# A change to a kernel

A Trainium2 kernel in raw Bass. Each change is traced through the code before it is run; then its result is given, and at the end why.

## The inputs

From the reference program:

~~~python
D_MODEL = 1024
BATCH = 1
SEQ = 1024
DEPTH = 1
DEC_BATCH = 8
DEC_SEQ = 16
PAST_LEN = 512
CHUNK = 64
N_MEM = 256
FOX_HEAD_DIM = 64
FOX_HEADS = D_MODEL // 128
FOX_WIDTH = FOX_HEADS * FOX_HEAD_DIM
POOL_WINDOWS = (2, 4, 8, 16)
POOL_GROUPS = 4
POOL_WIDTH = D_MODEL // 2
POOL_GROUP_DIM = POOL_WIDTH // POOL_GROUPS
POOL_HIST = 15
MEM_HEADS = 4
MEM_WIDTH = D_MODEL // 2
MEM_HEAD_DIM = MEM_WIDTH // MEM_HEADS
N_BRANCH = 3
D_FF = 4 * D_MODEL
Q_BLOCK = 128
EPS = 1e-6
FORGET_BIAS = 2.0
SPLIT_SIZES = (FOX_WIDTH, FOX_WIDTH, FOX_WIDTH, FOX_HEADS, POOL_WIDTH, MEM_WIDTH, N_BRANCH * D_MODEL)
IN_DIM = 3 * FOX_WIDTH + FOX_HEADS + POOL_WIDTH + MEM_WIDTH + N_BRANCH * D_MODEL
kernel_name = 'fox_pool_memory_hybrid_stream_step'
_drawn_inputs = setup_inputs
def setup_inputs(seed: int = 0) -> dict:
    key = jax.random.key(seed)
    ks = jax.random.split(key, 24)
    def nrm(k, shape, scale=1.0):
        return scale * jax.random.normal(k, shape, jnp.float32)
    D = D_MODEL
    return {
        'x_prompt': nrm(ks[0], (BATCH, SEQ, D)),
        'x_sample': nrm(ks[1], (DEC_BATCH, DEC_SEQ, D)),
        'mem_prompt': nrm(ks[2], (BATCH, N_MEM, D)),
        'cache_fox_k': nrm(ks[3], (DEPTH, DEC_BATCH, PAST_LEN, FOX_HEADS, FOX_HEAD_DIM)),
        'cache_fox_v': nrm(ks[4], (DEPTH, DEC_BATCH, PAST_LEN, FOX_HEADS, FOX_HEAD_DIM)),
        'cache_fox_logf': jax.nn.log_sigmoid(FORGET_BIAS + nrm(ks[5], (DEPTH, DEC_BATCH, PAST_LEN, FOX_HEADS), 0.5)),
        'cache_pool': nrm(ks[6], (DEPTH, DEC_BATCH, POOL_HIST, POOL_WIDTH)),
        'cache_mem_k': nrm(ks[7], (DEPTH, DEC_BATCH, N_MEM, MEM_HEADS, MEM_HEAD_DIM)),
        'cache_mem_v': nrm(ks[8], (DEPTH, DEC_BATCH, N_MEM, MEM_HEADS, MEM_HEAD_DIM)),
        'g_attn': 1.0 + nrm(ks[9], (DEPTH, D), 0.1),
        'w_in': nrm(ks[10], (DEPTH, D, IN_DIM), D ** -0.5),
        'b_f': FORGET_BIAS + nrm(ks[11], (DEPTH, FOX_HEADS), 0.1),
        'w_pool': nrm(ks[12], (DEPTH, POOL_GROUPS, POOL_GROUP_DIM, POOL_GROUP_DIM), POOL_GROUP_DIM ** -0.5),
        's_pool': 1.0 + nrm(ks[13], (DEPTH, POOL_WIDTH), 0.1),
        'g_mem': 1.0 + nrm(ks[14], (DEPTH, D), 0.1),
        'w_mkv': nrm(ks[15], (DEPTH, D, 2 * MEM_WIDTH), D ** -0.5),
        'w_br_fox': nrm(ks[16], (DEPTH, FOX_WIDTH, D), FOX_WIDTH ** -0.5),
        'w_br_pool': nrm(ks[17], (DEPTH, POOL_WIDTH, D), POOL_WIDTH ** -0.5),
        'w_br_mem': nrm(ks[18], (DEPTH, MEM_WIDTH, D), MEM_WIDTH ** -0.5),
        'w_out': nrm(ks[19], (DEPTH, D, D), D ** -0.5),
        'g_mlp': 1.0 + nrm(ks[20], (DEPTH, D), 0.1),
        'w_up': nrm(ks[21], (DEPTH, D, D_FF), D ** -0.5),
        'w_down': nrm(ks[22], (DEPTH, D_FF, D), D_FF ** -0.5),
        'g_final': 1.0 + nrm(ks[23], (D,), 0.1),
    }
def setup_inputs(seed=0):
    import zlib
    import numpy as np
    out = dict(_drawn_inputs(seed))
    spreads = {}
    factors = {}
    for name, (base, spread) in spreads.items():
        noise = np.random.default_rng([zlib.crc32(name.encode()), seed]).standard_normal(out[name].shape)
        drawn = base * np.exp(spread * noise) if base else spread * noise
        out[name] = __import__('jax').numpy.asarray(drawn.astype(out[name].dtype))
    for name, factor in factors.items():
        out[name] = (out[name] * factor).astype(out[name].dtype)
    return out
~~~

## The kernel

This version passes the check below. Parts that the changes do not touch are left out, as marked.

~~~python
from contextlib import ExitStack
from dataclasses import dataclass
import concourse.bass as bass
from concourse import mybir
ALU = mybir.AluOpType
ACT = mybir.ActivationFunctionType
F32 = mybir.dt.float32
F32R = mybir.dt.float32r
AX_X = mybir.AxisListType.X
P = 128
BIG = 2.0 ** 127
EPS = 1e-6
COMBOS = ((0, 0), (0, 1), (1, 0))
# ... lines 14 to 23 left out
def encoder_program(nc, x_prompt, x_sample, mem_prompt, cache_fox_k, cache_fox_v, cache_fox_logf, cache_pool,
# ... lines 25 to 29 left out
    SEQ = x_prompt.shape[1]
    NB, NQ = x_sample.shape[0], x_sample.shape[1]
    PAST = cache_fox_k.shape[2]
    FH, FD = cache_fox_k.shape[3], cache_fox_k.shape[4]
    MH, MD = cache_mem_k.shape[3], cache_mem_k.shape[4]
    NMEM = mem_prompt.shape[1]
# ... lines 36 to 39 left out
    KT = D // P
    BT = FW // P
    QT = SEQ // P
    NT = QT + 1
    T = NT * P
    TB = T // 3
    MT = NMEM // P
    ST = PAST // P
# ... lines 48 to 50 left out
    assert NB * NQ == P and FH * NQ == P and FW == PW == MH * MD == 512 and T == 3 * TB and SEQ == 1024
    C_F = 3 * FW
    C_U = C_F + FH
    C_QM = C_U + PW
# ... lines 55 to 60 stand in the diff
    wbr = [rows(w_br_fox), rows(w_br_pool), rows(w_br_mem)]
    xp_rows = x_prompt.rearrange("a (t p) d -> p (a t) d", p=P)
    xs_rows = x_sample.rearrange("b q d -> (b q) d")
# ... lines 64 to 67 left out
    vs_out = new_fox_v_s.rearrange("l b q h d -> (l b q) (h d)")
    mk_out = new_mem_k_p.rearrange("l a (t p) h d -> p (l a t) (h d)", p=P)
    mv_out = new_mem_v_p.rearrange("l a (t p) h d -> p (l a t) (h d)", p=P)
    negc_p = nc.dram_tensor("negc_prompt", (FH // 2, 2 * SEQ), F32, kind="Internal").ap()
# ... lines 72 to 80 left out
    def add(kind, i, j=0, src=None, kt=KT, blocks=3, halves=None, hi=0, c=-1):
        last = plan[-1] if plan else None
# ... lines 83 to 126 left out
    for it in range(NCH + 1):
# ... lines 128 to 137 left out
    at = {(s.kind, s.i, s.j): s for s in plan}
# ... lines 139 to 178 left out
    with ExitStack() as ctx:
        def sem(name):
            return ctx.enter_context(nc.semaphore(name))
        ps = ctx.enter_context(nc.psum_tensor("ps", [P, 8, 512], F32))
# ... lines 183 to 185 left out
        def tensor(name, shape, at, dt=F32):
            size = 4
            for n in shape[1:]:
                size *= n
            assert at % 32 == 0 and at + size <= SIZE, (name, at, size)
            return nc.alloc_sbuf_tensor_at(name, shape, dt, offset=BASE + at)
        def parts(name, shape, at):
            size = 4
            for n in shape[1:]:
                size *= n
            return [tensor(f"{name}_hi", shape, at, F32R), tensor(f"{name}_lo", shape, at + size, F32R)]
        A_AT, X_AT, W_AT = 0, 8 * KT * T, 8 * KT * T + 8 * BT * T
        C_AT = W_AT + 6 * 4 * KT * P
        A = parts("act", [P, KT, T], A_AT)
        X = parts("branch", [P, BT, T], X_AT)
        x_raw = tensor("branch_raw", [P, BT, T], X_AT + 4 * BT * T)
        w_raw = [tensor(f"w_raw{k}", [P, KT, P], W_AT + 4096 * k) for k in range(2)]
        W = [parts(f"w{k}", [P, KT, P], W_AT + 8192 + 8192 * k) for k in range(2)]
        ident = tensor("ident", [P, P], C_AT)
        kept = [tensor(f"negc_kept{k}", [P, P], C_AT + 512 + 512 * k) for k in range(2)]
        mask_new = tensor("mask_new", [P, NQ], C_AT + 1600)
        eps_t = tensor("eps_t", [P, 1], C_AT + 1664)
        s_col = tensor("s_col", [P, BT], C_AT + 1696)
        g_col = tensor("g_col", [P, KT], C_AT + 1728)
        cnt_col = tensor("cnt_col", [P, 16], C_AT + 1760)
# ... lines 211 to 216 stand in the diff
        x_in = [tensor(f"x_in{k}", [P, D], R_AT + 4096 * k) for k in range(4)]
        xs = [tensor(f"xs{k}", [P, D], R_AT + 16384 + 4096 * k) for k in range(3)]
        x_sq = tensor("x_sq", [P, D], R_AT + 28672)
        g_x = tensor("g_x", [P, D], R_AT + 32768)
        g_m = tensor("g_m", [P, D], R_AT + 36864)
        ME = [tensor(f"memn_{x}", [P, KT, NMEM], X_AT + 4 * T * (2 + BT * n), F32R) for n, x in enumerate(("hi", "lo"))]
        f_x, f_e, f_nl = [tensor(f"f_{n}", [FH, T], R2_AT + 4608 * k) for k, n in enumerate(("x", "e", "nl"))]
        f_zero = tensor("f_zero", [NB * FH, SEQ], R2_AT + 13824)
        f_c = tensor("f_c", [FH, SEQ], R2_AT + 17920)
# ... lines 226 to 247 left out
        fk = tensor("fox_k", [P, 2, SEQ], R2_AT + 16384, F32R)
# ... lines 249 to 254 left out
        kst = [tensor(f"kst{k}", [P, NMEM], R2_AT + 32768 + 1024 * k) for k in range(2)]
        QS = parts("qs", [P, BT, P], R3_AT + 5120)
        KS = parts("ks", [P, BT, P], R3_AT + 9216)
# ... lines 258 to 267 stand in the diff
        mv = parts("mem_v", [P, MT, 512], R_AT + 16384)
        mq_raw = [tensor(f"mem_q_raw{k}", [P, SEQ], R_AT + 24576 + 4096 * k) for k in range(2)]
        mq = [parts(f"mem_q{k}", [P, SEQ], R_AT + 32768 + 8192 * k) for k in range(2)]
        mp = [tensor(f"mem_p{k}", [P, NMEM], R_AT + (49152 + 1024 * k if k < 2 else 71680)) for k in range(3)]
        mpt = parts("mem_pt", [P, MT, 2 * P], R_AT + 51200)
        mo = [tensor(f"mem_o{k}", [P, SEQ], R_AT + 55296 + 4096 * k) for k in range(2)]
        mqs_raw = tensor("mqs_raw", [P, BT, P], R_AT + 63488)
# ... lines 275 to 281 stand in the diff
        gate1 = tensor("gate1", [P, T], R3_AT + 1536)
        gate2 = tensor("gate2", [P, T], R_AT + 4 * 7 * T)
        prod1 = [tensor(f"prod1{k}", [P, TB], R3_AT + 6144 + 1536 * k) for k in range(2)]
        prev = [tensor(f"prev{k}", [P, TB], R3_AT + 9216 + 1536 * k) for k in range(3)]
        M = parts("merge", [P, KT, T], R_AT)
        H = tensor("h", [P, KT, T], X_AT)
        E_AT = R_AT + 8 * KT * T
# ... lines 289 to 291 left out
        ones = tensor("ones", [P, P], E_AT + 16896)
# ... lines 293 to 314 left out
        fs = group("forget", "log", "turned", "tok", "cache_in", "new_in",
                   "cache_turned", "ext", "c", "cs", "c_stored", "stored", "b_in", "made")
        po = group("pool", "hist_in", "w_in", "w_hi", "w_lo", "hist_t", "clear", "u", "tail_t", "tail", "step",
                   "pooled", "d_hi", "d_lo", "stored", "mix", "mix_hi", "mix_lo")
        LOG = {n: i + 1 for i, n in enumerate(("sum", "neg", "exp", "plus", "ln", "logf", "neg_logf"))}
        tok_full = sem("tok_full")
        tok_stored = [sem(f"tok_stored{k}") for k in range(NTOK)]
        kst_stored = sem("kst_stored")
        at_s = group("at", "s_over", "s_read", "negmax", "exp", "recip", "p_ready", "t_over", "pt_hi", "pt_lo",
# ... lines 324 to 330 stand in the diff
        me = group("mem", "in", "hi", "lo", "q_in0", "q_in1", "q_hi", "q_lo")
        xr = group("refill", "in", "hi", "lo")
        ou = group("out", "xtok_in0", "xtok_in1", "turned", "x", "hg_hi", "hg_lo", "sq", "acc", "summed",
                   "rooted", "rstd")
        ff = group("ffn", "a", "hi", "lo")
        fin = group("fin", "turned", "h", "sq", "part", "root", "recip", "y")
        y_stored = [sem(f"y_stored{k}") for k in range(3)]
        lw = group("w_last", "in", "hi", "lo")
# ... lines 339 to 373 left out
        def split_hi(act, c):
# ... lines 375 to 380 left out
            nc.scalar.activation(W[c % 2][0][:, 0:kt, :], w_raw[c % 2][:, 0:kt, :], ACT.Copy).then_inc(w_hi, 1)
        def forget_hi(act):
            act.wait_ge(raw_full[0], 16)
            act.wait_ge(consts_made, 2)
            nc.scalar.activation(W[0][0][:, :, 0:FH], w_raw[0][:, :, 0:FH], ACT.Copy).then_inc(w_hi, 1)
        def forget_lo(dve):
            dve.wait_ge(w_hi, 1)
            nc.vector.tensor_tensor(W[0][0][:, :, F_LO:F_LO + FH], w_raw[0][:, :, 0:FH],
                                    W[0][0][:, :, 0:FH].bitcast(F32), ALU.subtract).then_inc(w_lo, 1)
        def split_lo(dve, c):
# ... lines 391 to 394 left out
            nc.vector.tensor_tensor(W[c % 2][1][:, 0:kt, :], w_raw[c % 2][:, 0:kt, :],
                                    W[c % 2][0][:, 0:kt, :].bitcast(F32), ALU.subtract).then_inc(w_lo, 1)
# ... lines 397 to 405 left out
        def place(u):
            c = query_tile(u) % 2 if u < UNITS else u % 2
            return slice(c * P, (c + 1) * P)
        def col(group_of, u):
            return group_of[u % 4]
        def turned_rows():
# ... lines 412 to 418 stand in the diff
            return u[:, 16 + SEQ:UW].rearrange("p (b t) -> p b t", b=NB)
        def mix_bank(n):
            return ps[:, (0, 1, 4)[n % 3], 0:TB]
        def norm_tile(t):
            if t < NT:
                return A, slice(t * P, (t + 1) * P), g_x, (xp_rows[:, t, :] if t < QT else xs_rows)
            return ME, slice((t - NT) * P, (t - NT + 1) * P), g_m, mem_rows[:, t - NT, :]
# ... lines 426 to 452 left out
        def _(sp):
# ... lines 454 to 479 left out
            sp.wait_ge(xn["turned"], NT + MT)
            sp.dma_start(p_hist[:], cache_pool.rearrange("l b j c -> (l b j) c")).then_inc(po["hist_in"], 16)
            sp.dma_start(wp_raw[:], w_pool.rearrange("l g c d -> c (l g) d")).then_inc(po["w_in"], 16)
            def forget(what):
                if what == "scan":
                    sp.wait_ge(fs["log"], LOG["neg_logf"])
                    for i in range(NB):
                        sp.dma_start(f_ext[i * FH:(i + 1) * FH, PAST:PAST + NQ],
                                     f_nl[:, SEQ + i * NQ:SEQ + (i + 1) * NQ]).then_inc(fs["new_in"], 16)
# ... lines 489 to 496 left out
                if what == "cs":
                    sp.wait_ge(fs["cs"], 1)
                    sp.dma_start(negc_s.rearrange("(r q) c -> r q c", q=NQ),
                                 f_cs[:].unsqueeze(1).broadcast_to([NB * FH, NQ, PAST + NQ])).then_inc(fs["c_stored"], 16)
            def load_negc(p):
# ... lines 502 to 506 left out
                for h in range(2):
                    sp.dma_start(negc[:, h, :], negc_p[p, h * SEQ:(h + 1) * SEQ].partition_broadcast(P)
# ... lines 509 to 513 left out
            def load_values(a, i):
                if a.base + i:
                    sp.wait_ge(sa["v_lo"], a.base + i)
# ... lines 517 to 524 stand in the diff
                sp.dma_start(sf["bias"][:], negc_s[i * FH * NQ:(i + 1) * FH * NQ, :]).then_inc(sa["bias_in"], 16)
            def fox(p, s):
                if s == 17 and p == BT - 1:
                    sp.wait_ge(at_s["t_over"], UNITS)
                    load_keys(samples[0], 0)
                if s == 18:
                    sp.wait_ge(at_s["o_done"], 8 * (p + 1))
                    sp.dma_start(o_fox[:, p, :], fo[:]).then_inc(at_s["o_stored"], 16)
                    if p == BT - 1:
                        sp.wait_ge(at_s["pv_over"], PAIRS)
# ... lines 535 to 537 left out
            def sample(k, s):
# ... lines 539 to 546 left out
                if a.new and s == 3 * NB - 3:
# ... lines 548 to 554 left out
                    for h in range(2):
                        sp.dma_start(mq_raw[h][:], mem_q[:, h, 0:SEQ]).then_inc(me[f"q_in{h}"], 16)
            def mem_parts():
                sp.wait_ge(sa["pv_over"], NB)
                sp.wait_ge(sa["v_lo"], NB)
                sp.dma_start(mqs_raw[:], mem_q[:, :, SEQ:T]).then_inc(me["in"], 16)
            def mem(s):
                if s % QT == 4 and s // QT + 2 < MH and s < M_UNITS:
                    h = s // QT + 2
                    sp.wait_ge(me["q_lo"], h - 1)
                    sp.dma_start(mq_raw[h % 2][:], mem_q[:, h, 0:SEQ]).then_inc(me[f"q_in{h % 2}"], 16)
                if s % QT == 2 and s > QT:
                    h = s // QT - 1
                    sp.wait_ge(at_s["o_done"], PAIRS + QT // 2 * (h + 1))
                    sp.dma_start(o_mem[:, h, :], mo[h % 2][:]).then_inc(at_s["o_stored"], 16)
                if s == 18:
                    sp.wait_ge(me["lo"], 3)
                    load_keys(samples[1], 0)
                    load_values(samples[1], 0)
            def refill(k):
# ... lines 575 to 577 left out
                for g in range(BT):
                    sp.dma_start(x_raw[:, g, 0:SEQ], (o_mem if k else o_fox)[:, g, :]).then_inc(xr["in"], 16)
# ... lines 580 to 599 left out
            def load_xtok(n):
# ... lines 601 to 604 left out
                cs = slice(n * P, (n + 1) * P)
                sp.dma_start(xtok[n % 2][:, 0:QT, :], xp_rows[:, :, cs]).then_inc(ou[f"xtok_in{n % 2}"], 16)
                sp.dma_start(xtok[n % 2][:, QT, :], xs_rows[:, cs]).then_inc(ou[f"xtok_in{n % 2}"], 16)
# ... lines 608 to 615 left out
            for s in plan[FIRST:]:
                for x in range(s.halves):
# ... lines 618 to 640 left out
                    if s.kind in ("memturn", "kturn", "vturn") or s.kind == "qm" and x % 2:
# ... lines 642 to 645 left out
                        cs = slice(s.i * P, (s.i + 1) * P)
                        if s.kind == "memturn":
                            cs = slice(s.i // 2 * P, (s.i // 2 + 1) * P)
                            sp.dma_start((mv_out if s.i % 2 else mk_out)[:, :, cs], buf[:, 0:MT, :]).then_inc(stored, 16)
                        elif s.kind == "qm":
                            sp.dma_start(mem_q[:, s.i, cols(j)], buf[:].rearrange("p t c -> p (t c)")).then_inc(stored, 16)
                        else:
                            big, rest = (kp_out, ks_out) if s.kind == "kturn" else (vp_out, vs_out)
                            tiles = min(3, QT - 3 * j)
                            sp.dma_start(big[:, 3 * j:3 * j + tiles, cs], buf[:, 0:tiles, :]).then_inc(stored, 16)
                            if j == 2:
                                sp.dma_start(rest[:, cs], buf[:, 2, :]).then_inc(stored, 16)
# ... lines 658 to 688 left out
        def _(pool):
# ... lines 690 to 744 left out
            for k in range(2):
                pool.wait_ge(prod_stored[k], 16 * 3 * KT // 2)
            pool.wait_ge(at_s["o_stored"], 16 * BT)
            for i in range(NB):
                if i:
                    pool.wait_ge(sa["s_over"], i)
                for x in range(2):
                    last = nc.gpsimd.tensor_copy(sf["kt"][x][:, :, ST * P:ST * P + NQ],
# ... lines 753 to 765 stand in the diff
                                        ALU.mult).then_inc(at_s["p_ready"], 1)
            pool.wait_ge(me["q_lo"], MH)
            nc.gpsimd.memset(ones[:], 1.0).then_inc(sa["ones"], 1)
        @block.tensor
        def _(pe):
# ... lines 771 to 797 left out
            pe.wait_ge(xn["done"], NT + MT)
            def forget(what):
# ... lines 800 to 806 left out
                pe.wait_ge(fs["cache_in"], 16 * ST)
# ... lines 808 to 835 left out
            def fox(p, s):
# ... lines 837 to 850 left out
                def values(u):
                    h, j = u // QT, (n + u) // 2
                    pe.wait_ge(at_s["pt_lo"], n + u + 1)
                    if j:
                        pe.wait_ge(at_s["o_done"], j)
                    blocks = max(query_tile(u - 1), query_tile(u)) + 1
                    for x in range(blocks):
                        lo = P if x == blocks - 1 else 0
# ... lines 859 to 862 left out
                    last.then_inc(at_s["pv_over"], 1)
# ... lines 864 to 872 left out
                if s >= 4 and s % 2 == 0:
                    if s == 4:
                        pe.wait_ge(at_s["v_lo"], 3 * (p + 1))
# ... lines 876 to 893 left out
            def sample(k, s):
                a, (i, part) = samples[k], divmod(s, 3)
                c, b = a.base + i, a.b
                def scores():
# ... lines 898 to 900 left out
                    if a.new:
                        pe.wait_ge(sa["k_new"], c + 1)
# ... lines 903 to 907 left out
                    if i >= 2:
                        pe.wait_ge(sa["o_done"], c - 1)
# ... lines 910 to 915 left out
                    for j in range(4):
                        pe.wait_ge(sa["kt_lo"], 4 * c + j + 1)
                        for n, (x, y) in enumerate(COMBOS):
                            first, end = j == 0 and n == 0, j == 3 and n == 2
                            stat = b["qpad"][x][:, j * P:(j + 1) * P]
                            for z in range(parts_of):
                                last = nc.tensor.matmul(ps[:, 2 + z, 0:w], stat, b["kt"][y][:, j, z * w:(z + 1) * w],
                                                        start=first, stop=end)
                    last.then_inc(sa["s_over"], 1)
                def values():
# ... lines 926 to 947 stand in the diff
                    pe.wait_ge(sa["p_ready"], c + 1)
                    if i:
                        pe.wait_ge(sa["om"], c)
                    elif a.new:
                        pe.wait_ge(at_s["o_done"], PAIRS)
                    else:
                        pe.wait_ge(at_s["o_done"], PAIRS + M_PAIRS)
                    for t in range(a.tiles):
                        last = nc.tensor.transpose(ps[:, 4, t * P:(t + 1) * P], b["p"][:, t * P:(t + 1) * P], ident[:])
                    if a.new:
# ... lines 958 to 974 left out
            def mem(s):
                def scores(u):
# ... lines 977 to 979 left out
                    if u == 0:
                        pe.wait_ge(me["lo"], 3)
# ... lines 982 to 987 left out
                def values(u):
                    h, j = u // QT, u // 2
                    pe.wait_ge(at_s["pt_lo"], UNITS + u + 1)
                    if j:
                        pe.wait_ge(at_s["o_done"], PAIRS + j)
                    else:
                        pe.wait_ge(sa["om"], NB)
# ... lines 995 to 999 left out
                    last.then_inc(at_s["pv_over"], 1)
# ... lines 1001 to 1019 left out
            def rstd_sums():
                pe.wait_ge(sa["ones"], 1)
# ... lines 1022 to 1135 left out
        def _(act):
# ... lines 1137 to 1191 left out
            def pool_hi(g):
                if g == 0:
                    act.wait_ge(po["w_in"], 16)
                    nc.scalar.activation(wp[0][:], wp_raw[:], ACT.Copy).then_inc(po["w_hi"], 1)
                act.wait_ge(po["pooled"], g + 1)
                nc.scalar.activation(X[0][:, g, :], pooled[:], ACT.Copy).then_inc(po["d_hi"], 1)
# ... lines 1198 to 1214 left out
            def turned_parts(u, dst, blocks):
                act.wait_ge(at_s["t_over"], u + 1)
                if u % 2 == 0 and u:
                    act.wait_ge(at_s["pv_over"], u // 2)
                nc.scalar.activation(dst[0][:, 0:blocks, place(u)], turned_tiles()[:, 0:blocks, :],
                                     ACT.Copy).then_inc(at_s["pt_hi"], 1)
            def fox(p, s):
# ... lines 1222 to 1226 left out
                if s >= 4 and s % 2 == 0:
                    h = (s - 3) // QT
                    r, other = slice(FD * h, FD * (h + 1)), slice(FD * (1 - h), FD * (2 - h))
                    act.wait_ge(at_s["pv_over"], (u - 3) // 2 + 1)
                    nc.scalar.activation(fot[r, :], ps[other, 4, 0:2 * P], ACT.Copy).then_inc(at_s["o_low"], 1)
# ... lines 1232 to 1235 left out
            def mem_parts():
                act.wait_ge(sa["ot_over"], NB)
                act.wait_ge(sa["v_lo"], NB)
                act.wait_ge(me["in"], 48)
                nc.scalar.activation(mk[0][:], mk_raw[:], ACT.Copy).then_inc(me["hi"], 1)
                queries_hi(0)
                nc.scalar.activation(mv[0][:], mv_raw[:], ACT.Copy).then_inc(me["hi"], 1)
                nc.scalar.activation(MQS[0][:], mqs_raw[:], ACT.Copy).then_inc(me["hi"], 1)
            def queries_hi(h):
# ... lines 1245 to 1247 left out
                nc.scalar.activation(mq[h % 2][0][:], mq_raw[h % 2][:], ACT.Copy).then_inc(me["q_hi"], 1)
# ... lines 1249 to 1258 left out
            def keys_hi(a, i, part):
                c = a.base + i
                if i == 0 and part == 0:
                    act.wait_ge(at_s["pv_over"], PAIRS if a.new else PAIRS + M_PAIRS)
                elif part == 0:
                    act.wait_ge(sa["s_over"], c)
                for j in (2 * part, 2 * part + 1):
                    act.wait_ge(sa["kt_over"], 4 * c + j + 1)
                    nc.scalar.activation(a.b["kt"][0][:, j, 0:a.tiles * P], ps[:, j % 2, 0:a.tiles * P],
                                         ACT.Copy).then_inc(sa["kt_hi"], 1)
            def sample(k, s):
                a, (i, part) = samples[k], divmod(s, 3)
                c, b = a.base + i, a.b
# ... lines 1272 to 1285 stand in the diff
                        nc.scalar.activation(p, p, ACT.Exp, bias=col(MX, c), scale=-1.0,
                                             accum_out=col(SUM, c)).then_inc(sa["exp"], 1)
                    else:
# ... lines 1289 to 1291 left out
                        nc.scalar.activation(p, ps[:, 2, 0:a.tiles * P], ACT.Exp, bias=col(NM, c), scale=M_SCALE,
                                             accum_out=col(SUM, c)).then_inc(sa["exp"], 1)
                    act.wait_ge(sa["recip"], c + 1)
                    nc.scalar.activation(p, p, ACT.Copy, scale=col(RC, c)).then_inc(sa["p_ready"], 1)
                elif part == 0:
# ... lines 1297 to 1306 stand in the diff
                    if i + 1 < NB:
                        keys_hi(a, i + 1, 0)
                    act.wait_ge(sa["v_in"], 16 * (c + 1))
                    if i:
                        act.wait_ge(sa["pv_over"], c)
                    nc.scalar.activation(b["v"][0][:], b["vraw"][:], ACT.Copy).then_inc(sa["v_hi"], 1)
                elif i + 1 < NB:
                    keys_hi(a, i + 1, 1)
            def refill(k, g):
                if g == 0:
                    act.wait_ge(xr["in"], 16 * BT * (k + 1))
                nc.scalar.activation(X[0][:, g, 0:SEQ], x_raw[:, g, 0:SEQ], ACT.Copy).then_inc(xr["hi"], 1)
                if k and g == BT - 1:
                    act.wait_ge(sa["o_done"], 2 * NB)
                    nc.scalar.activation(X[0][:, :, SEQ:T], sm["os"][:], ACT.Copy).then_inc(xr["hi"], 1)
# ... lines 1322 to 1326 left out
            def last_hi(q):
                act.wait_ge(lw["in"], 16)
                nc.scalar.activation(LW[0][:, :, last_piece(q)], last_raw[:, :, last_piece(q)], ACT.Copy).then_inc(lw["hi"], 1)
            def fin_rows(t):
# ... lines 1331 to 1333 left out
                nc.scalar.activation(y_h[t % 4][:], fin_banks(t).rearrange("p b c -> p (b c)"),
                                     ACT.Copy).then_inc(fin["h"], 1)
# ... lines 1336 to 1373 left out
            def leave(s, j):
# ... lines 1375 to 1394 left out
                if s.kind == "br":
                    if s.i == 2:
                        i = 3 * s.j + j
                        act.wait_ge(mg["added"], 3 * KT + i + 1)
                        nc.scalar.activation(M[0][:, s.j, cols(j)], prod1[i % 2][:], ACT.Copy, scale=0.5).then_inc(mg["hi"], 1)
# ... lines 1400 to 1405 left out
                if s.kind == "memkv":
# ... lines 1407 to 1410 left out
                    nc.scalar.activation(kst[s.i % 2][:], src[:, 0:NMEM], ACT.Copy).then_inc(free, 1)
# ... lines 1412 to 1492 left out
        def _(dve):
# ... lines 1494 to 1565 left out
            def pool_means(g):
# ... lines 1567 to 1596 left out
                nc.vector.tensor_tensor(pooled[:, 0:w], pooled[:, 0:w], raw[:, 16:16 + w],
                                        ALU.subtract).then_inc(po["pooled"], 1)
# ... lines 1599 to 1602 left out
                nc.vector.tensor_tensor(X[1][:, g, :], pooled[:], X[0][:, g, :].bitcast(F32),
                                        ALU.subtract).then_inc(po["d_lo"], 1)
            def mix(n):
                g, j = divmod(n, 3)
                dve.wait_ge(po["mix_hi"], n + 1)
                nc.vector.scalar_tensor_tensor(out=X[1][:, g, cols(j)], in0=mix_bank(n), scalar=s_col[:, g:g + 1],
                                               in1=X[0][:, g, cols(j)].bitcast(F32), op0=ALU.mult,
                                               op1=ALU.subtract).then_inc(po["mix_lo"], 1)
# ... lines 1611 to 1613 left out
            def turned_parts(u, dst, blocks):
                cs = place(u)
                dve.wait_ge(at_s["pt_hi"], u + 1)
                nc.vector.tensor_tensor(dst[1][:, 0:blocks, cs], turned_tiles()[:, 0:blocks, :],
                                        dst[0][:, 0:blocks, cs].bitcast(F32), ALU.subtract).then_inc(at_s["pt_lo"], 1)
            def fox(p, s):
# ... lines 1620 to 1637 left out
                if s >= 4 and s % 2 == 0:
# ... lines 1639 to 1644 left out
                    nc.vector.tensor_tensor(fo[r, i * P:(i + 2) * P], ps[r, 4, 0:2 * P], fot[r, :],
                                            ALU.add).then_inc(at_s["o_done"], 1)
            def mem_parts():
                for n, (dst, src) in enumerate(((mk, mk_raw), (mv, mv_raw), (MQS, mqs_raw))):
                    dve.wait_ge(me["hi"], n + 1)
                    nc.vector.tensor_tensor(dst[1][:], src[:], dst[0][:].bitcast(F32), ALU.subtract).then_inc(me["lo"], 1)
                    if n == 0:
                        queries_lo(0)
            def queries_lo(h):
                dve.wait_ge(me["q_hi"], h + 1)
                nc.vector.tensor_tensor(mq[h % 2][1][:], mq_raw[h % 2][:], mq[h % 2][0][:].bitcast(F32),
                                        ALU.subtract).then_inc(me["q_lo"], 1)
            def mem(s):
# ... lines 1658 to 1667 left out
                if s >= 4 and s % 2 == 0:
                    h, i = divmod(s - 3, QT)
                    j = (s - 3) // 2
                    dve.wait_ge(at_s["pv_over"], PAIRS + j + 1)
                    if h >= 2 and i == 1:
                        dve.wait_ge(at_s["o_stored"], 16 * (BT + h - 1))
                    nc.vector.tensor_copy(mo[h % 2][:, (i - 1) * P:(i + 1) * P],
                                          ps[:, 4, 0:2 * P]).then_inc(at_s["o_done"], 1)
                if s % QT == 2 and s // QT + 1 < MH:
                    queries_lo(s // QT + 1)
            def keys_lo(a, i, part):
                c = a.base + i
                for j in (2 * part, 2 * part + 1):
                    dve.wait_ge(sa["kt_hi"], 4 * c + j + 1)
                    nc.vector.tensor_tensor(a.b["kt"][1][:, j, 0:a.tiles * P], ps[:, j % 2, 0:a.tiles * P],
                                            a.b["kt"][0][:, j, 0:a.tiles * P].bitcast(F32),
                                            ALU.subtract).then_inc(sa["kt_lo"], 1)
            def queries(a, i):
# ... lines 1686 to 1688 left out
                for x in range(2):
                    w = P + NQ * per
                    for h in range(per):
                        r = slice(P // per * h, P // per * (h + 1))
# ... lines 1693 to 1695 left out
            def first(k, part):
                a = samples[k]
                if part == 0:
                    dve.wait_ge(at_s["pv_over"], PAIRS + M_PAIRS * k)
                    for n in range(2):
                        if a.new:
# ... lines 1702 to 1710 stand in the diff
                    dve.wait_ge(sa["q_clear"], k + 1)
                    queries(a, 0)
            def sample(k, s):
                a, (i, part) = samples[k], divmod(s, 3)
                c, b = a.base + i, a.b
                def masked_out():
                    dve.wait_ge(sa["pv_over"], c)
                    if c >= 2:
# ... lines 1719 to 1731 stand in the diff
                    nc.vector.tensor_tensor(new, new, mask_new[:], ALU.add).then_inc(sa["masked"], 1)
                    dve.wait_ge(sa["masked"], c + 1)
                    dve.wait_ge(sa["s_over"], c + 1)
# ... lines 1735 to 1738 left out
                    nc.vector.tensor_tensor_reduce(out=b["p"][:].rearrange(two, a=2), in0=ps[:, 2:4, 0:a.width() // 2],
                                                   in1=b["bias"][:].rearrange(two, a=2), scale=-1.0, scalar=3.0e38,
                                                   op0=ALU.add, op1=ALU.min,
                                                   accum_out=col(MX, c)).then_inc(sa["s_read"], 1)
                elif part == 0 and i < NB:
                    dve.wait_ge(sa["s_over"], c + 1)
                    nc.vector.tensor_reduce(col(MX, c), ps[:, 2, 0:a.tiles * P], AX_X, ALU.max).then_inc(sa["max"], 1)
# ... lines 1746 to 1750 left out
                if part == 0 and i:
                    masked_out()
                if part == 0 and i == NB:
# ... lines 1754 to 1765 stand in the diff
                    if i + 1 < NB:
                        keys_lo(a, i + 1, 0)
                        queries(a, i + 1)
                elif part == 2:
                    if i + 1 < NB:
                        keys_lo(a, i + 1, 1)
                    dve.wait_ge(sa["v_hi"], c + 1)
                    nc.vector.tensor_tensor(b["v"][1][:], b["vraw"][:], b["v"][0][:].bitcast(F32),
                                            ALU.subtract).then_inc(sa["v_lo"], 1)
            def refill(k, g):
                n = k * BT + g + 1
                dve.wait_ge(xr["hi"], n)
                nc.vector.tensor_tensor(X[1][:, g, 0:SEQ], x_raw[:, g, 0:SEQ], X[0][:, g, 0:SEQ].bitcast(F32),
                                        ALU.subtract).then_inc(xr["lo"], 1)
                if k and g == BT - 1:
                    dve.wait_ge(xr["hi"], n + 1)
                    nc.vector.tensor_tensor(X[1][:, :, SEQ:T], sm["os"][:], X[0][:, :, SEQ:T].bitcast(F32),
                                            ALU.subtract).then_inc(xr["lo"], 1)
# ... lines 1784 to 1787 left out
            def last_lo(q):
                dve.wait_ge(lw["hi"], q + 1)
                nc.vector.tensor_tensor(LW[1][:, :, last_piece(q)], last_raw[:, :, last_piece(q)],
                                        LW[0][:, :, last_piece(q)].bitcast(F32), ALU.subtract).then_inc(lw["lo"], 1)
            def fin_add(s):
# ... lines 1793 to 1797 left out
                nc.vector.tensor_tensor(half, bank(s.b), half, ALU.add).then_inc(bank_free[s.b % 3], 1)
# ... lines 1799 to 1833 left out
            def values_lo(s, j):
                n, w = tok_use(s.kind, s.i, j), min(3, QT - 3 * j)
                dve.wait_ge(ev_hi, s.e + j + 1)
                nc.vector.tensor_tensor(fv[:, 3 * j:3 * j + w, 1:3, :],
                                        tok[tok_buf(n)][:, 0:w, :].rearrange("p t (h c) -> p t h c", c=FD),
                                        fv[:, 3 * j:3 * j + w, 0:4:3, :].bitcast(F32),
                                        ALU.subtract).then_inc(at_s["v_lo"], 1)
            def leave(s, j):
# ... lines 1842 to 1844 left out
                if s.kind in ("q", "k"):
                    dst, rest, scale = (fq, QS, FD ** -0.5) if s.kind == "q" else (fk, KS, 1.0)
                    dve.wait_ge(ev_hi, s.e + j + 1)
                    high, low = dst if s.kind == "q" else (dst, dst)
# ... lines 1849 to 1970 left out
~~~

## The check

Each version is built for the chip and then run in the instruction-level simulator with its race detector on. The run must end, and the outputs must be finite and agree with the reference within bounds. A version can fail by a data race, a semaphore race, a deadlock, NaN or inf, wrong values, a read of memory that it has not written, or a refusal by the build. The simulator fills memory that was never written with NaN and refuses most reads of bytes that still belong to an earlier tile.

## Change 1, to the kernel above

~~~diff
--- before.py
+++ after.py
@@ -55,6 +55,7 @@
     C_G = C_QM + MH * MD
     LAST = SEQ - 2 * TB
     F_LO = 32
+    V_LO = 32
     NTOK = 5
     rows = lambda w: w.rearrange("a (k p) n -> p (a k) n", p=P)
     win, wmkv, wout, wup, wdown = rows(w_in), rows(w_mkv), rows(w_out), rows(w_up), rows(w_down)
@@ -211,6 +212,7 @@
         small = tensor("small", [P, 20], C_AT + 1824)
         MX, NM, SUM, RC = [[small[:, 4 * i + k:4 * i + k + 1] for k in range(4)] for i in range(4)]
         PAD = small[:, 16:17]
+        o_part = tensor("o_part", [P, 4, NQ], C_AT + 1920)
         R_AT = C_AT + 2176
         R2_AT = R_AT + 44544
         R3_AT = R_AT + 76800
@@ -258,10 +260,11 @@
         sf = dict(kraw=tensor("foxs_kraw", [P, ST, 512], R_AT), kt=parts("foxs_kt", [P, 4, ST * P + NQ], R_AT + 8192),
                   qpad=parts("foxs_qpad", [P, 4 * (P + 2 * NQ)], R_AT + 25088),
                   bias=tensor("foxs_bias", [P, PAST + NQ], R_AT + 30208), om=tensor("foxs_om", [P, 512], R_AT + 32768),
-                  pt=parts("foxs_pt", [P, ST + 1, P], R_AT + 36864),
+                  pt=tensor("foxs_pt", [P, ST + 1, 2, 2, P // 2], R_AT + 36864, F32R),
                   p=tensor("foxs_p", [P, PAST + NQ], R_AT + 41984),
-                  vnraw=tensor("foxs_vnraw", [NQ, 512], R_AT + 46144), v=parts("foxs_v", [P, ST, 512], R_AT + 48256),
-                  vraw=tensor("foxs_vraw", [P, ST, 512], R_AT + 64640), vn=parts("foxs_vn", [P, 512], R_AT + 72832))
+                  vnraw=tensor("foxs_vnraw", [V_LO + NQ, 512], R_AT + 46144), v=parts("foxs_v", [P, ST, 512], R_AT + 48256),
+                  vraw=tensor("foxs_vraw", [P, ST, 512], R_AT + 64640), vn=tensor("foxs_vn", [P, 512], R_AT + 72832, F32R),
+                  vnh=tensor("foxs_vnh", [V_LO + NQ, 512], R_AT + 74880, F32R))
         mk_raw = tensor("mem_k_raw", [P, MH, NMEM], R_AT)
         mv_raw = tensor("mem_v_raw", [P, MT, 512], R_AT + 4096)
         mk = parts("mem_k", [P, MH, NMEM], R_AT + 8192)
@@ -275,7 +278,8 @@
         MQS = parts("mqs", [P, BT, P], R_AT + 65536)
         sm = dict(kraw=tensor("mems_kraw", [P, MT, 512], R_AT), vraw=tensor("mems_vraw", [P, MT, 512], R_AT + 4096),
                   kt=parts("mems_kt", [P, 4, MT * P], R_AT + 8192), v=parts("mems_v", [P, MT, 512], R_AT + 16384),
-                  p=tensor("mems_p", [P, MT * P], R_AT + 24576), pt=parts("mems_pt", [P, MT, P], R_AT + 25600),
+                  p=tensor("mems_p", [P, MT * P], R_AT + 24576),
+                  pt=tensor("mems_pt", [P, MT, 1, 2, P // 2], R_AT + 25600, F32R),
                   om=tensor("mems_om", [P, 512], R_AT + 27648),
                   os=tensor("mems_os", [P, 4, P], R_AT + 69632),
                   qpad=parts("mems_qpad", [P, 4 * (P + NQ)], R_AT + 31744))
@@ -324,7 +328,7 @@
                      "pv_over", "o_low", "o_done", "negc_in0", "negc_in1", "v_lo", "masked", "o_stored")
         sa = group("sample", "k_in", "v_in", "vn_in", "bias_in", "q_clear", "q_pad", "kt_over", "kt_hi", "kt_lo",
                    "s_over", "masked", "s_read", "negmax", "exp", "recip", "p_ready", "pt_over", "pt_hi", "pt_lo",
-                   "v_hi", "v_lo", "pv_over", "om", "ot_over", "o_hi", "o_done", "ones", "max", "k_new", "vn")
+                   "v_hi", "v_lo", "pv_over", "om", "ot_over", "o_part", "o_sum", "o_hi", "o_done", "ones", "max", "k_new", "vn")
         mg = group("merge", "added", "hi", "lo")
         prod_stored = [sem(f"prod_stored{k}") for k in range(2)]
         prev_in = [sem(f"prev_in{k}") for k in range(3)]
@@ -412,7 +416,15 @@
             return ps[:, 2, :].rearrange("p (j w) -> p j w", w=P)
         def own_block(h):
             r = slice(FD * h, FD * (h + 1))
-            return r, turned_rows()[r, :, h * NQ:(h + 1) * NQ]
+            return [(r, turned_rows()[r, :, lo + h * NQ:lo + (h + 1) * NQ]) for lo in (0, P // 2)]
+        def p_parts(a, x):
+            return a.b["pt"][:, 0:a.tiles, :, x, :]
+        def p_turned(a):
+            w = P if a.new else P // 2
+            return ps[:, 4, 0:a.tiles * P].rearrange("p (t q) -> p t q", q=P)[:, :, 0:w].rearrange(
+                "p t (g c) -> p t g c", c=P // 2)
+        def new_turned():
+            return ps[0:NQ, 3, P:2 * P].rearrange("p (g c) -> p g c", c=P // 2)
         def turned_tiles():
             return ps[:, 2:4, :].rearrange("p a (x q) -> p (a x) q", q=P)
         def pooled_view(u):
@@ -517,8 +529,9 @@
                 sp.dma_start(a.b["vraw"][:], a.vd[i]).then_inc(sa["v_in"], 16)
                 if a.new:
                     if i:
-                        sp.wait_ge(sa["vn"], 2 * i)
-                    sp.dma_start(sf["vnraw"][:], vs_out[i * NQ:(i + 1) * NQ, :]).then_inc(sa["vn_in"], 16)
+                        sp.wait_ge(sa["vn"], 3 * i)
+                    for lo in (0, V_LO):
+                        sp.dma_start(sf["vnraw"][lo:lo + NQ, :], vs_out[i * NQ:(i + 1) * NQ, :]).then_inc(sa["vn_in"], 16)
             def load_bias(i):
                 if i:
                     sp.wait_ge(sa["s_read"], i)
@@ -753,13 +766,17 @@
                                                  KS[x][:, :, i * NQ:(i + 1) * NQ].bitcast(F32))
                 last.then_inc(sa["k_new"], 1)
                 pool.wait_ge(sa["q_clear"], 1)
-                pool.wait_ge(sa["vn_in"], 16 * (i + 1))
+                pool.wait_ge(sa["vn_in"], 32 * (i + 1))
+                pool.wait_ge(sa["k_new"], i + 1)
                 if i:
                     pool.wait_ge(sa["pv_over"], i)
-                new, high = sf["vnraw"], sf["vn"][0][0:NQ, :]
-                nc.gpsimd.tensor_copy(high, new[:]).then_inc(sa["vn"], 1)
-                pool.wait_ge(sa["vn"], 2 * i + 1)
-                nc.gpsimd.tensor_tensor(sf["vn"][1][0:NQ, :], new[:], high.bitcast(F32), ALU.subtract).then_inc(sa["vn"], 1)
+                new, low = sf["vnraw"], slice(V_LO, V_LO + NQ)
+                nc.gpsimd.tensor_copy(sf["vnh"][low, :], new[low, :]).then_inc(sa["vn"], 1)
+                pool.wait_ge(sa["vn"], 3 * i + 1)
+                nc.gpsimd.tensor_copy(sf["vn"][0:NQ, :], new[0:NQ, :]).then_inc(sa["vn"], 1)
+                pool.wait_ge(sa["vn"], 3 * i + 2)
+                nc.gpsimd.tensor_tensor(sf["vn"][low, :], new[low, :], sf["vnh"][low, :].bitcast(F32),
+                                        ALU.subtract).then_inc(sa["vn"], 1)
             for u in range(M_UNITS):
                 pool.wait_ge(at_s["recip"], UNITS + u + 1)
                 nc.gpsimd.tensor_scalar(mp[u % 3][:], mp[u % 3][:], col(RC, UNITS + u), None,
@@ -926,22 +943,26 @@
                     pe.wait_ge(sa["pt_lo"], c)
                     pe.wait_ge(sa["v_lo"], c)
                     if a.new:
-                        pe.wait_ge(sa["vn"], 2 * c)
-                    for n, (x, y) in enumerate(COMBOS):
+                        pe.wait_ge(sa["vn"], 3 * c)
+                    groups = 2 if a.new else 1
+                    w = 512 // groups
+                    for g in range(groups):
+                        cs = slice(g * w, (g + 1) * w)
                         for t in range(a.tiles):
-                            end = n == 2 and t == a.tiles - 1 and not a.new
-                            last = nc.tensor.matmul(ps[:, 4, :], b["pt"][x][:, t, :], b["v"][y][:, t, :],
-                                                    start=(n == 0 and t == 0), stop=end)
+                            for y in range(2):
+                                last = nc.tensor.matmul(ps[:, 4, cs], b["pt"][:, t, g, :, :], b["v"][y][:, t, cs],
+                                                        start=(t == 0 and y == 0),
+                                                        stop=(t == a.tiles - 1 and y == 1 and not a.new))
                         if a.new:
-                            last = nc.tensor.matmul(ps[:, 4, :], b["pt"][x][:, a.tiles, :], b["vn"][y][:],
-                                                    start=False, stop=(n == 2))
+                            last = nc.tensor.matmul(ps[:, 4, cs], b["pt"][:, a.tiles, g, :, :], b["vn"][:, cs],
+                                                    start=False, stop=True)
                     last.then_inc(sa["pv_over"], 1)
                 def turned_out():
                     pe.wait_ge(sa["om"], c)
                     if i < NB:
                         pe.wait_ge(sa["s_read" if a.new else "exp"], c + 1)
                     for j in range(4):
-                        lo = j * (P - NQ * a.heads // 4)
+                        lo = j * P - (j % 2 * 2 * NQ if a.new else j * NQ)
                         last = nc.tensor.transpose(ps[:, 2, lo:lo + P], b["om"][:, j * P:(j + 1) * P], ident[:])
                     last.then_inc(sa["ot_over"], 1)
                 def turn():
@@ -1272,14 +1293,19 @@
                 p = b["p"][:, 0:a.width()]
                 def out():
                     act.wait_ge(sa["ot_over"], c)
+                    if c >= 2:
+                        act.wait_ge(sa["o_done"], c - 1)
                     if a.new:
                         for h in range(2):
-                            r, src = own_block(h)
-                            last = nc.scalar.activation(X[0][r, :, SEQ + (i - 1) * NQ:SEQ + i * NQ], src, ACT.Copy)
-                        last.then_inc(sa["o_hi"], 1)
+                            r, src = own_block(h)[1]
+                            last = nc.scalar.activation(o_part[r, :, :], src, ACT.Copy)
+                        last.then_inc(sa["o_part"], 1)
+                        act.wait_ge(sa["o_sum"], c)
+                        nc.scalar.activation(X[0][:, :, SEQ + (i - 1) * NQ:SEQ + i * NQ], o_part[:],
+                                             ACT.Copy).then_inc(sa["o_hi"], 1)
                     else:
-                        nc.scalar.activation(b["os"][:, :, (i - 1) * NQ:i * NQ], turned_rows()[:, :, 0:NQ],
-                                             ACT.Copy).then_inc(sa["o_done"], 1)
+                        nc.scalar.activation(o_part[:], turned_rows()[:, :, P // 2:P // 2 + NQ],
+                                             ACT.Copy).then_inc(sa["o_part"], 1)
                 if part == 0 and i < NB:
                     if a.new:
                         act.wait_ge(sa["s_read"], c + 1)
@@ -1297,10 +1323,10 @@
                     out()
                 elif part == 1:
                     act.wait_ge(sa["pt_over"], c + 1)
-                    last = nc.scalar.activation(b["pt"][0][:, 0:a.tiles, :],
-                                                ps[:, 4, 0:a.tiles * P].rearrange("p (t q) -> p t q", q=P), ACT.Copy)
+                    last = nc.scalar.activation(p_parts(a, 0), p_turned(a), ACT.Copy)
                     if a.new:
-                        last = nc.scalar.activation(b["pt"][0][0:NQ, a.tiles, :], ps[0:NQ, 3, P:2 * P], ACT.Copy)
+                        for lo in (0, V_LO):
+                            last = nc.scalar.activation(b["pt"][lo:lo + NQ, a.tiles, :, 0, :], new_turned(), ACT.Copy)
                     last.then_inc(sa["pt_hi"], 1)
                     if i:
                         out()
@@ -1702,9 +1728,9 @@
                             dve.wait_ge(prod_stored[n], 16 * 3 * KT // 2)
                     for x in range(2):
                         last = nc.vector.memset(a.b["qpad"][x][:].bitcast(F32), 0.0)
-                        if a.new:
-                            nc.vector.memset(a.b["vn"][x][:].bitcast(F32), 0.0)
-                            last = nc.vector.memset(a.b["pt"][x][:, a.tiles, :].bitcast(F32), 0.0)
+                    if a.new:
+                        nc.vector.memset(a.b["vn"][:].bitcast(F32), 0.0)
+                        last = nc.vector.memset(a.b["pt"][:, a.tiles, :, :, :].bitcast(F32), 0.0)
                     last.then_inc(sa["q_clear"], 1)
                 keys_lo(a, 0, part)
                 if part == 1:
@@ -1719,13 +1745,19 @@
                         dve.wait_ge(sa["ot_over"], c - 1)
                     nc.vector.tensor_copy(b["om"][:], ps[:, 4, :]).then_inc(sa["om"], 1)
                 def out():
+                    dve.wait_ge(sa["o_part"], c)
                     if a.new:
+                        for h in range(2):
+                            r, src = own_block(h)[0]
+                            last = nc.vector.tensor_tensor(o_part[r, :, :], src, o_part[r, :, :], ALU.add)
+                        last.then_inc(sa["o_sum"], 1)
                         dve.wait_ge(sa["o_hi"], c)
                         cs = slice(SEQ + (i - 1) * NQ, SEQ + i * NQ)
-                        for h in range(2):
-                            r, src = own_block(h)
-                            last = nc.vector.tensor_tensor(X[1][r, :, cs], src, X[0][r, :, cs].bitcast(F32), ALU.subtract)
-                        last.then_inc(sa["o_done"], 1)
+                        nc.vector.tensor_tensor(X[1][:, :, cs], o_part[:], X[0][:, :, cs].bitcast(F32),
+                                                ALU.subtract).then_inc(sa["o_done"], 1)
+                    else:
+                        nc.vector.tensor_tensor(b["os"][:, :, (i - 1) * NQ:i * NQ], turned_rows()[:, :, 0:NQ],
+                                                o_part[:], ALU.add).then_inc(sa["o_done"], 1)
                 if part == 0 and i < NB and a.new:
                     dve.wait_ge(sa["bias_in"], 16 * (c + 1))
                     new = b["bias"][:, a.tiles * P:a.width()]
@@ -1754,12 +1786,11 @@
                     out()
                 elif part == 1:
                     dve.wait_ge(sa["pt_hi"], c + 1)
-                    last = nc.vector.tensor_tensor(b["pt"][1][:, 0:a.tiles, :],
-                                                   ps[:, 4, 0:a.tiles * P].rearrange("p (t q) -> p t q", q=P),
-                                                   b["pt"][0][:, 0:a.tiles, :].bitcast(F32), ALU.subtract)
+                    last = nc.vector.tensor_tensor(p_parts(a, 1), p_turned(a), p_parts(a, 0).bitcast(F32), ALU.subtract)
                     if a.new:
-                        last = nc.vector.tensor_tensor(b["pt"][1][0:NQ, a.tiles, :], ps[0:NQ, 3, P:2 * P],
-                                                       b["pt"][0][0:NQ, a.tiles, :].bitcast(F32), ALU.subtract)
+                        for lo in (0, V_LO):
+                            last = nc.vector.tensor_tensor(b["pt"][lo:lo + NQ, a.tiles, :, 1, :], new_turned(),
+                                                           b["pt"][0:NQ, a.tiles, :, 0, :].bitcast(F32), ALU.subtract)
                     last.then_inc(sa["pt_lo"], 1)
                     if i:
                         out()
~~~

### Trace

1. Hunks in order.
- `V_LO = 32`; `o_part` [128,4,16] at C_AT+1920.
- `sf["pt"]` becomes one F32R tensor [128,5,2,2,64]; `vnraw` has 48 partitions; `vn` is single; `vnh` is new. `sm["pt"]` becomes [128,2,1,2,64].
- New semaphores `o_part`, `o_sum`; helpers `own_block`, `p_parts`, `p_turned`, `new_turned`.
- SP: two DMAs into `vnraw`, wait `vn >= 3*i`.
- Pool: three `vn` instructions a trip, new wait on `k_new`.
- PE: `values()` regrouped in bank 4; transpose offsets in bank 2.
- ACT and DVE: `out()` goes through `o_part`; `pt` parts rewritten; memsets regrouped.

2. Space. `o_part` is 256 B, 1920 to 2176, and R_AT starts at C_AT+2176; `small` ends at 1904. `sf["pt"]` is 5·256·4 = 5120 B, 36864 to 41984, where `p` starts. `vnraw` ends at 48192, below 48256. `vn` takes 72832 to 74880, `vnh` 74880 to 76928, the range of the old low part. `sm["pt"]` is 2048 B, 25600 to 27648. Nothing grows.

3. The `vn` counts. SP adds 32 to `vn_in` a trip; Pool waits 32, 64, ..., 256. Could DMAs of trip i+1 fill the count of trip i? `sp.wait_ge(sa["vn"], 3 * i)` holds them until Pool has finished all three reads of the trip before. Pool raises `vn` to 3i+1, 3i+2, 3i+3, each behind a wait on the previous value. PE waits 3c: 3 at c=1, 24 at c=8. The rewrite of `vn` follows `pv_over >= i`, and the memset precedes through `q_clear`. The subtract reads `new[low]` and `vnh[low]`, both starting at partition 32, both written before it.

4. The matmuls. For g=0 the stationary operand holds 64 high and 64 low columns of rows 0-63, against value columns 0:256; g=1 holds rows 64-127 against 256:512. With rows ordered head·16+q, heads 0-3 meet columns 0-255. Does `start=True` at g=1 damage group 0? The Trainium skill, PSUM — Partial Sum Buffer, states that a first matmul clears the written-bits of the bank and leaves the data, and warns against two open groups. Group 0 ends with `stop=True` before g=1 begins, so only one is open. In the new-token tile, partitions 0:16 and 32:48 hold the same p parts, against high and low values; the other partitions are zero from the two memsets.

5. The transposes, new case. `lo` is 0, 96, 256, 352. Head 2j+h has high rows at (j%2)·32+16h, so it lands at column 128j+16h, and its low rows at 128j+64+16h. j=1 overwrites 96:128, while j=0 needs 0:32 and 64:96. j=3 overwrites 352:384, while j=2 needs 256:288 and 320:352. In the memory case `lo` is 0, 112, 224, 336; the high rows land at 128j, the low rows at 128j+64 (64, 192, 320, 448), each ending below the next `lo` (80<112, 208<224, 336=336). `own_block` reads exactly these columns.

6. `o_part` ordering. ACT writes after `ot_over >= c` and `o_done >= c-1`, so DVE's subtract from the trip before has finished. DVE waits `o_part >= c` and adds, ACT waits `o_sum >= c`, DVE waits `o_hi >= c`. Is DVE's own add visible to its subtract? `o_hi` follows `o_sum`, which the last add raises, so the chain passes through ACT. Bank 2 is read by ACT first and DVE second, ordered by `o_part`. `o_done` still reaches 16 for `refill`. At the step into the memory samples, i=1 gives c=9 and the wait is 8, the last new-sample count.

7. Deadlock in part 1? ACT raises `pt_hi` before `out()`. DVE waits `pt_hi`, raises `pt_lo`, then waits `o_part`, which ACT raises before waiting `o_sum`. At i=NB both engines run `out()` in part 0 in the same order. No cycle appears. From i=2 on, PE's `scores()` write to bank 2 waits `o_done >= c-1`, now raised by DVE after both reads.

8. New ACT operands. `b["pt"][32:48, 4, :, 0, :]` is written from `ps[0:16, 3, ...]`: the output starts at partition 32 and the input at 0. The Trainium skill does not say whether ScalarE may shift partitions; the printed `fot[r, :]` from `ps[other, 4, ...]` has this form with 64 partitions. The start is a quadrant boundary. `p_parts` has three free dims, [4,2,64] against `p_turned` [4,2,64], and [2,1,64] on both sides for memory.

9. New DVE operands. At lo=32 the subtract has in0 `new_turned()` in PSUM at partition 0, in1 `b["pt"][0:NQ, ...]` in SBUF at partition 0, output at 32. The Trainium skill, VectorE: DVE Perf Modes, says the build refuses differing start partitions among SBUF inputs, and that the hang needs two SBUF inputs in different quadrants. Here one input is SBUF, and at most one is PSUM. The adds take `src` and `o_part[r]` on the same `r`. The final subtract has `o_part[:]` and `X[0]` both at partition 0. The read of the high part follows `pt_hi >= c+1`, raised by the last ACT copy on a FIFO queue.

10. PE operands. The stationary `b["pt"][:, t, g, :, :]` is [128,2,64], 128 contiguous elements, F32R. The moving operand is F32R with 256 or 512 columns. `vn` receives an F32R write from Pool's copy and subtract, with `vnh` read through `bitcast(F32)`. How the builder takes a two-dim free pattern for the stationary operand is not decided by printed lines.

11. Same-engine neighbours. On DVE the two adds write `o_part` partitions 0:64 and 64:128, disjoint. The `pt` writes cover t<4, then t=4 at 0:16 and 32:48, with x=1, disjoint. The rewrite of `pt` for the next sample follows `pt_over >= c+1`; PE matmuls complete in program order, and the order of `values()` and `turn()` sits in omitted lines untouched by the diff. ACT's read of `o_part` follows its own writes through `o_part` and `o_sum`. Pool's reads of `vnh` follow `vn >= 3i+2`. No wait was removed: DVE's `o_hi` wait remains.

12. Precision. The product now has all four high/low terms instead of three, and the halves are added in fp32 before the split into `X`.

13. Weighing. No traced count, offset or ordering fails. The riskiest new access is ACT's write to `o_part` while DVE may still read the previous sample's sum, closed by `act.wait_ge(sa["o_done"], c - 1)`. What stays open is the builder's handling of the shifted partitions and the [2,64] stationary pattern, which would show as a refusal. The forecast is a pass.

Verdict before the run: it passes the check (chance of passing: 77 in 100).

### Result

The version failed with a data race.

~~~text
RaceCondition: Serialization hazard (Pool instruction with Q7 core 0 reading SBUF partitions 32-47 then Pool instruction with Q7 core 2 reading SBUF partitions 32-47): the earlier instruction is Pool instruction #221 and engine Pool is only synchronized with Pool instructions through #220 when the current instruction issues; two Q7 cores both reading, or both writing, the same 16 SBUF partitions at the same time can corrupt data and hang the Pool engine (seen on trn2 hardware). Make the Pool engine wait for the earlier instruction's completion before it issues the current one.
Earlier instruction:
I-1815 :  PL TensorTensor wait:S[sample_vn]>=2 out=[dt.float32r@foxs_vn_146_set+16384:[[512, 16], [1, 512]]] in=[dt.float32@foxs_vnraw_142_set+16384:[[512, 16], [1, 512]], dt.float32@foxs_vnh_147_set+16384:[[512, 16], [1, 512]]] op=AluOpType.subtract  update:S[sample_vn]++1
Current instruction:
I-1817 :  PL TensorCopy wait:S[sample_s_over]>=1 out=[dt.float32r@foxs_kt_hi_134_set+512:[[2112, 128], [528, 4], [1, 16]]] in=[dt.float32@ks_hi_131_set+16:[[512, 128], [128, 4], [1, 16]]] 
~~~

## Trying a fix

The message names two Pool instructions. The earlier is #221, the subtract into `sf["vn"][low, :]` with wait `sample_vn >= 2`, so trip 0. The current one is the first `kt` copy of trip 1, waiting `sample_s_over >= 1`. Q7 cores are counted from an operand's start partition. With `low` starting at `V_LO = 32`, core 0 reads partitions 32-47; the copy starts at 0, so its core 2 reads them too. `s_over >= 1` follows the scores of sample 0, not its subtract, and nothing else waits for `vn = 3`. The change moved the subtract from partition 0 to 32 and guarded only its entry, with `k_new`. Pool must see `vn >= 3 * i + 3` before its next instruction. A wait at the trip's end covers trips 1 to 7 and also the `mp` instructions after the loop.

~~~diff
--- before.py
+++ after.py
@@ -778,4 +778,5 @@
                 nc.gpsimd.tensor_tensor(sf["vn"][low, :], new[low, :], sf["vnh"][low, :].bitcast(F32),
                                         ALU.subtract).then_inc(sa["vn"], 1)
+                pool.wait_ge(sa["vn"], 3 * i + 3)
             for u in range(M_UNITS):
                 pool.wait_ge(at_s["recip"], UNITS + u + 1)
~~~

Trip i raises `vn` to exactly 3i+3, so the wait holds Pool until its own subtract completes, and core 2 cannot start the next copy beside core 0. The count comes only from Pool instructions already issued, so no cycle arises, and later increments follow the wait. The two entries inside a trip already wait on `k_new` and `vn`. The risk is a second fault in the reworked `pt`, `vnraw` or `o_part` accesses, which this early stop may have hidden. Chance of passing: 78 in 100.

The patched version passed the check.

The run confirms that waiting for `vn >= 3 * i + 3` closes the reported overlap and that no further fault shows; it was not run on a chip. The patch cures the fault and gives up only the overlap of a trip's subtract with the next Pool work. "Nothing else waits for `vn = 3`" is false: SP and PE do, but neither holds this copy. The subtract's own entry is guarded by the wait on `3 * i + 2`; `k_new` guards the entry of the copy into `vnh`. The need before `mp` is likely already met through `pv_over`.

## Why change 1 failed

The deciding rule comes from the message: two Q7 cores must not both read, or both write, the same 16 partitions unordered, even in different tensors. The Trainium skill, GPSIMD Engine Reference, agrees that consecutive Pool instructions are no barrier between cores. Before the change the subtract used `[0:NQ]`, core 0's partitions in both instructions, which protected the same unwaited pair. Harm on a chip, corruption or a hang, is the message's statement; a chip was not run.

The trace in hindsight. Step 3 says Pool raises `vn` "each behind a wait on the previous value". In the failing version only 3i+1 and 3i+2 have such a Pool wait. The value 3i is awaited by SP and PE, and reaches Pool through `vn_in` and `pv_over`, before the trip's first `vn` instruction but only after the `sf["kt"]` copies have issued.

For Pool, step 11 checked only "Pool's reads of `vnh` follow `vn >= 3i+2`". It never paired the subtract with the first copy of the next trip, as if instructions on different tensors could not conflict and a start at partition 32 changed nothing for the cores.

The diff carried the sign: the new `pool.wait_ge(sa["k_new"], i + 1)` and the wait on `3 * i + 2` order Pool instructions that share no bytes. Step 13, "No traced count, offset or ordering fails", falls with these. It also called ACT's write to `o_part` the riskiest access and left only a refusal by the build open, while the fault lay on Pool.

Step 2 miscounts `sm["pt"]`: [128,2,1,2,64] takes 2·1·2·64·4 = 1024 B, 25600 to 26624, not 2048 B. The slip is harmless, since the tensor only shrinks. The other byte sums of step 2 and the offsets of step 5 recount correctly.

To carry over. When a change moves the start partition of a Pool instruction's operand, count the Q7 cores from each operand's start. Where a different core reads the same 16 partitions in another Pool instruction, or a different core writes them in both, the later instruction must be ordered after the earlier one's completion, even where the tensors differ. Check the instructions before and after it, the first of the next loop trip included; where the same core serves those partitions in both, this hazard needs no wait.
